# Deferral of the odd-column gated product and its Strassen-like sums in the second up-projection phase (`glu`), with a simplified delay table

A Trainium2 kernel in Tile, reviewed for correctness before it was run.

## The reference

~~~python
import jax, jax.numpy as jnp
from jax import lax
import numpy as np
D_MODEL = 1024
BATCH = 1
SEQ = 512
DEPTH = 1
CHUNK = 64
CONV_WIDTH = D_MODEL // 2
CONV_GROUPS = 8
CONV_K = 3
ATTN_HEADS = 8
HEAD_DIM = 64
ATTN_WIDTH = ATTN_HEADS * HEAD_DIM
N_BRANCH = 2
Q_BLOCK = 128
FFN_HIDDEN = 2816
FFN_CONV_K = 3
EPS = 1e-6
IN_SPLITS = (CONV_WIDTH, CONV_WIDTH, CONV_WIDTH, ATTN_WIDTH, ATTN_WIDTH, ATTN_WIDTH, ATTN_HEADS, N_BRANCH * D_MODEL)
IN_WIDTH = sum(IN_SPLITS)
kernel_name = "hybrid_gated_conv_fox_convffn"
def rms_norm(x, g):
    x32 = x.astype(jnp.float32)
    y = x32 * lax.rsqrt(jnp.mean(x32 * x32, axis=-1, keepdims=True) + EPS)
    return y.astype(x.dtype) * g
def causal_dwconv(x, w):
    K = w.shape[0]
    S = x.shape[1]
    xp = jnp.pad(x, ((0, 0), (K - 1, 0), (0, 0)))
    y = xp[:, K - 1:K - 1 + S, :] * w[K - 1]
    for k in range(K - 1):
        y = y + xp[:, k:k + S, :] * w[k]
    return y
def forgetting_attention(q, k, v, log_f):
    B, S, H, hd = q.shape
    scale = 1.0 / np.sqrt(hd).astype(np.float32)
    F = jnp.cumsum(log_f, axis=1).transpose(0, 2, 1)
    qh = q.transpose(0, 2, 1, 3).astype(jnp.float32) * scale
    kh = k.transpose(0, 2, 1, 3).astype(jnp.float32)
    vh = v.transpose(0, 2, 1, 3).astype(jnp.float32)
    nb = S // Q_BLOCK
    q_blocks = qh.reshape(B, H, nb, Q_BLOCK, hd).transpose(2, 0, 1, 3, 4)
    fq_blocks = F.reshape(B, H, nb, Q_BLOCK).transpose(2, 0, 1, 3)
    k_pos = jnp.arange(S)
    def one_block(args):
        q_blk, fq_blk, i = args
        q_pos = i * Q_BLOCK + jnp.arange(Q_BLOCK)
        s = jnp.einsum('bhqd,bhkd->bhqk', q_blk, kh) + fq_blk[..., None] - F[:, :, None, :]
        s = jnp.where(k_pos[None, :] <= q_pos[:, None], s, -jnp.inf)
        p = jax.nn.softmax(s, axis=-1)
        return jnp.einsum('bhqk,bhkd->bhqd', p, vh)
    o = lax.map(one_block, (q_blocks, fq_blocks, jnp.arange(nb)))
    o = o.transpose(1, 0, 3, 2, 4).reshape(B, S, H * hd)
    return o.astype(q.dtype)
def setup_inputs(seed: int = 0) -> dict:
    key = jax.random.key(seed)
    ks = jax.random.split(key, 16)
    f32 = jnp.float32
    L = DEPTH
    x = jax.random.normal(ks[0], (BATCH, SEQ, D_MODEL), f32)
    norm_mix_g = 1.0 + 0.02 * jax.random.normal(ks[1], (L, D_MODEL), f32)
    w_in = jax.random.normal(ks[2], (L, D_MODEL, IN_WIDTH), f32) * D_MODEL ** -0.5
    b_f = 2.0 + 0.5 * jax.random.normal(ks[3], (L, ATTN_HEADS), f32)
    b_gate = 0.02 * jax.random.normal(ks[4], (L, N_BRANCH * D_MODEL), f32)
    conv_mix_w = jax.random.normal(ks[5], (L, CONV_K, CONV_WIDTH), f32) * CONV_K ** -0.5
    w_out_conv = jax.random.normal(ks[6], (L, CONV_WIDTH, D_MODEL), f32) * CONV_WIDTH ** -0.5
    w_out_attn = jax.random.normal(ks[7], (L, ATTN_WIDTH, D_MODEL), f32) * ATTN_WIDTH ** -0.5
    w_o = jax.random.normal(ks[8], (L, D_MODEL, D_MODEL), f32) * D_MODEL ** -0.5
    norm_ffn_g = 1.0 + 0.02 * jax.random.normal(ks[9], (L, D_MODEL), f32)
    w_up = jax.random.normal(ks[10], (L, D_MODEL, 2 * FFN_HIDDEN), f32) * D_MODEL ** -0.5
    conv_ffn_w = jax.random.normal(ks[11], (L, FFN_CONV_K, 2 * FFN_HIDDEN), f32) * FFN_CONV_K ** -0.5
    w_down = jax.random.normal(ks[12], (L, FFN_HIDDEN, D_MODEL), f32) * FFN_HIDDEN ** -0.5
    norm_f_g = 1.0 + 0.02 * jax.random.normal(ks[13], (D_MODEL,), f32)
    return {"x": x, "norm_mix_g": norm_mix_g, "w_in": w_in, "b_f": b_f, "b_gate": b_gate,
            "conv_mix_w": conv_mix_w, "w_out_conv": w_out_conv, "w_out_attn": w_out_attn,
            "w_o": w_o, "norm_ffn_g": norm_ffn_g, "w_up": w_up, "conv_ffn_w": conv_ffn_w,
            "w_down": w_down, "norm_f_g": norm_f_g}
def reference(x, norm_mix_g, w_in, b_f, b_gate, conv_mix_w, w_out_conv, w_out_attn,
              w_o, norm_ffn_g, w_up, conv_ffn_w, w_down, norm_f_g):
    B, S, _ = x.shape
    split_idx = list(np.cumsum(IN_SPLITS)[:-1])
    for l in range(DEPTH):
        h = rms_norm(x, norm_mix_g[l])
        proj = h @ w_in[l]
        cb, cc, cin, q, k, v, f_logit, g_logit = jnp.split(proj, split_idx, axis=-1)
        u = causal_dwconv(cc * cin, conv_mix_w[l])
        y_conv = (cb * u) @ w_out_conv[l]
        log_f = jax.nn.log_sigmoid((f_logit + b_f[l]).astype(jnp.float32))
        o = forgetting_attention(q.reshape(B, S, ATTN_HEADS, HEAD_DIM),
                                 k.reshape(B, S, ATTN_HEADS, HEAD_DIM),
                                 v.reshape(B, S, ATTN_HEADS, HEAD_DIM), log_f)
        y_attn = o @ w_out_attn[l]
        gates = jax.nn.sigmoid(g_logit + b_gate[l])
        g_conv, g_attn = jnp.split(gates, 2, axis=-1)
        x = x + (g_conv * y_conv + g_attn * y_attn) @ w_o[l]
        h = rms_norm(x, norm_ffn_g[l])
        up = causal_dwconv(h @ w_up[l], conv_ffn_w[l])
        a, b = jnp.split(up, 2, axis=-1)
        x = x + (jax.nn.silu(a) * b) @ w_down[l]
    return rms_norm(x, norm_f_g)
_drawn_inputs = setup_inputs
def setup_inputs(seed=0):
    import zlib
    import numpy as np
    out = dict(_drawn_inputs(seed))
    spreads = {}
    factors = {'norm_mix_g': 2.673, 'b_gate': 8.0, 'norm_ffn_g': 11.562, 'norm_f_g': 7.506}
    for name, (base, spread) in spreads.items():
        noise = np.random.default_rng([zlib.crc32(name.encode()), seed]).standard_normal(out[name].shape)
        drawn = base * np.exp(spread * noise) if base else spread * noise
        out[name] = __import__('jax').numpy.asarray(drawn.astype(out[name].dtype))
    for name, factor in factors.items():
        out[name] = (out[name] * factor).astype(out[name].dtype)
    return out
~~~

## The kernel before

This version passed the check below.

Parts that the change does not touch are left out, as marked.

~~~python
from contextlib import ExitStack
import concourse.bass as bass
import concourse.tile as tile
from concourse import mybir
from concourse.masks import make_identity
from concourse._compat import with_exitstack
F32 = mybir.dt.float32
F32R = mybir.dt.float32r
AF = mybir.ActivationFunctionType
ALU = mybir.AluOpType
P = 128
D = 1024
S = 512
KB = D // P
NT = S // P
H = 8
HD = 64
CW = 512
FFN = 2816
NP = FFN // P
EPS = 1e-6
AHEAD = 3
LOOK = 7
NRAW = {"raw": AHEAD + 1, "rf": 4, "rg": 2}
NWARM = 9
NPP = 4
NCT = 5
BIG = 1e30
PADL, PADR = 16, 120
G1, G2, GF, BG, CM, CF, BF = 0, 8, 16, 24, 40, 52, 184
ME, MO = 185, 186
NV = 187
VW = 4 * HD + H
VB = 4 * HD
VOFF = 64
PADW = {"h": 32, "l": 16}
PHASES = ((0, 12), (12, NP))
NG = 42
NF = 7
STEPS = (
# ... lines 41 to 45 left out
GJ = 2
GATES = tuple(((j, q), (j, q + 1)) for j in range(GJ, KB) for q in (0, 2))
PLAIN = [(m, k) for m in (6, 7) for k in range(*PHASES[1])]
PCUTS = (0, 8, 12, 20)
SUP = ((1, 2, 5), (14, 17))
XF = (26, 0)
UPD = tuple(tuple(((j, q), (j, q + 1)) for j in js for q in (0, 2)) for js in SUP)
DOUBLES = GATES + UPD[0] + STEPS[0] + UPD[1] + STEPS[1]
NU = [len(GATES), len(GATES + UPD[0] + STEPS[0])]
ND = [NU[i] + len(UPD[i]) for i in range(2)]
GROUPS = {"gate": (2, 4, 1), "up0": (2, 4, 1), "up1": (2, 4, 1), 0: (2, (0, 3, 14, 18, 22, 26), 1), 1: (2, 3, 1)}
@with_exitstack
def block_kernel(ctx, tc, xT, vecs, wv, win, wmix, wo, wup, wst, wdp, outT):
    nc = tc.nc
    PSUM = bass.MemoryType.PSUM
    cp = ctx.enter_context(tc.tile_pool(name="cp", bufs=1))
    wp = ctx.enter_context(tc.tile_pool(name="wp", bufs=2))
    ps = ctx.enter_context(tc.tile_pool(name="ps", bufs=1, space=PSUM))
    def keep(ins):
        return tc.keep_in_program_order(ins)
    def bank(i, name):
        return ps.tile([P, S], F32, tag=f"b{i}", name=name)
# ... lines 68 to 73 left out
    vec = cp.tile([P, NV], F32, tag="vec", name="vec")
# ... lines 75 to 77 left out
    ident = cp.tile([P, P], F32, tag="ident", name="ident")
    make_identity(nc, ident)
    ones = cp.tile([P, P], F32, tag="ones", name="ones")
    nc.vector.memset(ones, 1.0)
    tbl = cp.tile([4 * H, 1], F32, tag="tbl", name="tbl")
# ... lines 83 to 130 left out
    def load(upto):
        for k in range(len(raws), min(upto, len(stream) - 1) + 1):
# ... lines 133 to 137 left out
            raw = pools[tag].tile([P, D], F32, tag=tag, name=f"raw_{nm}", bufs=NRAW[tag])
# ... lines 139 to 144 left out
    dr = ctx.enter_context(tc.tile_pool(name="dr", bufs=1, space=bass.MemoryType.DRAM))
    made, todo_bg = {}, []
    def make_forms(n0, n1, key, start=0):
# ... lines 148 to 154 left out
        for g, (a, b) in enumerate(zip(cuts, cuts[1:])):
            m = len(DOUBLES[a]) * P
            f = dr.tile([P, b - a, 4 * m], F32, tag=f"f{a}", name=f"f{a}")
            w = wst[a:b].rearrange("n p c -> p n c")
            x0, x1, x2 = w[:, :, 3 * m : 5 * m], w[:, :, 5 * m : 7 * m], w[:, :, 7 * m : 8 * m]
            for n in range(a, b):
                made[n] = f[:, n - a, :]
            def put(dst, src):
                return lambda: keep(nc.sync.dma_start(dst, src))
            def add(dst, src):
                return lambda: keep(nc.gpsimd.dma_start(dst, src, accum_op=ALU.add))
            f0, f1, f2 = f[:, :, : 2 * m], f[:, :, 2 * m : 3 * m], f[:, :, 3 * m :]
# ... lines 167 to 169 left out
    def slot():
        while todo_bg and todo_bg[0][0] <= make_forms.slot:
            todo_bg.pop(0)[1]()
        make_forms.slot += 1
    def run_later(k, us):
        n = 0
        while n < len(later):
# ... lines 177 to 184 left out
    def flush(banks=None):
        def wanted(w):
            return set(w[2]) & set(banks) if banks is not None else True
        while any(map(wanted, later)):
            n = next(n for n, w in enumerate(later) if banks is None or wanted(w) or w[0] < len(parts))
            with after_split():
                later.pop(n)[3]()
    def flush_only(tags):
        while n := [n for n, w in enumerate(later) if set(w[2]) & set(tags)]:
            with after_split():
                later.pop(n[0])[3]()
    def split(hl=None):
# ... lines 197 to 201 left out
        if hl is None:
            hl = []
            for x in "hl":
                if k == 0:
                    wp.tile([P, PADW[x]], F32, tag=f"pad{x}", name=f"pad_{x}")
                w0 = VOFF if k < KB else 0
                hl.append(wp.tile([P, D], F32R, tag=f"w{x}", name=f"w{x}_{nm}", bufs=2)[:, w0 : w0 + ncol])
# ... lines 209 to 229 left out
        run_later(k, {"u": 1.7, "P": 1.6, "F": 0.75, "i": 3.0, "m": 3.0, "d": 0 if nm == "dp1" else 2.1}.get(nm[0], 3.5))
    def chunk(name, hl=None):
        k = chunk.n
        chunk.n += 1
# ... lines 234 to 264 left out
    ex = cp.tile([P, 2 * NT], F32, tag="ex", name="ex")
# ... lines 266 to 268 left out
    def rstd_col(sums, n, bc, name, root=False):
# ... lines 270 to 276 left out
        ms = cp.tile([P, NT], F32, tag="ms", name=f"ms_{name}", bufs=2)
        if root:
            nc.scalar.activation(ms[:, :n], pc[:, :n], AF.Sqrt, scale=1.0 / D, bias=eps)
            rc = cp.tile([P, NT], F32, tag="rc", name=f"rc_{name}", bufs=2)
# ... lines 281 to 283 left out
        rc = cp.tile([P, NT], F32, tag="rc", name=f"rc_{name}", bufs=2)
# ... lines 285 to 294 left out
    def rstd_sb(pb, name):
        rb = cp.tile([P, S], F32, tag="rb", name=f"rb_{name}")
# ... lines 297 to 299 left out
    abp = ab.enter_context(tc.tile_pool(name="abp", bufs=1))
    abp.tile([P, PADL], F32, tag="pad", name="pad_ab")
    xgh = abp.tile([P, KB, S], F32R, tag="xgh", name="xgh")
    xgl = abp.tile([P, KB, S], F32R, tag="xgl", name="xgl")
    oth = abp.tile([P, 4, S], F32R, tag="oth", name="oth")
    otl = abp.tile([P, 4, S], F32R, tag="otl", name="otl")
    ych = abp.tile([P, 4, S], F32R, tag="ych", name="ych")
    ycl = abp.tile([P, 4, S], F32R, tag="ycl", name="ycl")
    yg = ExitStack()
    yp = yg.enter_context(tc.tile_pool(name="yp", bufs=1))
    xt = yp.tile([P, KB, S], F32, tag="xt", name="xt")
    at = ExitStack()
    ap = at.enter_context(tc.tile_pool(name="ap", bufs=1, side="right"))
    def ct(name):
        return ap.tile([P, S], F32, tag="ct", name=name, bufs=NCT)
    strip = ap.tile([P, S], F32, tag="strip", name="strip")
# ... lines 316 to 325 left out
    v2 = ap.tile([P, NT, 4, 2, 2, HD], F32R, tag="v2", name="v2")
    QB = [ap.tile([P, 2, S], F32R, tag=f"qb{i}", name=f"qb{i}") for i in range(2)]
    KBt = [ap.tile([P, 2, S], F32R, tag=f"kb{i}", name=f"kb{i}") for i in range(2)]
# ... lines 329 to 333 left out
    def load_x(kb, cs=slice(0, S)):
        if kb == len(xs):
            if kb % 2 == 0:
                if kb == 4:
                    ap.tile([P, S], F32, tag="pp", name="pp_", bufs=NPP)
                    ap.tile([P, 4], F32, tag="m", name="m_", bufs=6)
                load_x.t = ap.tile([P, 2, S], F32, tag="qt" if kb < 4 else "ka", name=f"xs{kb}", bufs=2)
# ... lines 341 to 352 left out
    def square_x(kb):
# ... lines 354 to 356 left out
        sq = ap.tile([P, S], F32, tag="pp", name=f"sq{kb}", bufs=NPP)
# ... lines 358 to 419 left out
    AUX = (HD, 0)
# ... lines 421 to 425 left out
    QT, KA = {}, {}
    def put_f(dst, f0, eng):
        eng.dma_start(dst.bitcast(F32), fr[f0 : f0 + H + 1 : H, :].bitcast(F32))
    def evac_qk(pr, isq):
        def f(p):
# ... lines 431 to 436 left out
            a = ap.tile([P, 2, S], F32R, tag="qt" if isq else "ka", name=f"a_{nm}", bufs=2)
# ... lines 438 to 481 left out
    PT, PA = {}, {}
    KR = (HD + 4, P)
    def scores(pr, e, qb):
# ... lines 485 to 492 left out
        m = ap.tile([P, 4], F32, tag="m", name=f"m{pr}{e}{qb}", bufs=6)
# ... lines 494 to 496 left out
        pt = ap.tile([P, S], F32, tag="pp", name=f"pp{pr}{e}{qb}", bufs=NPP)
# ... lines 498 to 503 left out
    def transp(pr, e, qb):
        n = (qb + 1) * P
        half, r = qb // 2, qb % 2
        if r == 0:
            PT[pr, e, half] = [
                ap.tile([P, 2 * half + 2, 2 * P], F32R, tag=f"pt{x}{half}", name=f"pt{x}{pr}{e}{half}", bufs=2)
# ... lines 510 to 521 left out
    def attend(pr, half):
# ... lines 523 to 534 left out
        oc = ap.tile([P, 2 * P], F32, tag="oc", name=f"oc{pr}{half}")
# ... lines 536 to 548 left out
    fr = ap.tile([4 * H, S], F32R, tag="fr", name="fr")
    zn = ap.tile([P, NT, 4, H], F32, tag="zn", name="zn")
# ... lines 551 to 555 left out
    z, e, o = (ap.tile([n, S], F32, tag="pp", name=nm, bufs=NPP) for nm in ("fz", "fe", "fo"))
    def forget():
# ... lines 558 to 562 left out
        nc.vector.tensor_sub(z, z, e)
        nc.gpsimd.memset(o, 1.0)
        nc.vector.tensor_tensor_scan(e, o, z, 0.0, op0=ALU.mult, op1=ALU.add)
    def forget_rows():
        hi = ap.tile([n, S], F32R, tag="ct", name="fh", bufs=NCT)
        nc.scalar.activation(hi, e, AF.Copy)
        nc.vector.tensor_sub(e, e, hi.bitcast(F32))
        nc.vector.tensor_scalar_mul(e, e, mo)
        nc.vector.scalar_tensor_tensor(fr, hi.bitcast(F32), me, e, op0=ALU.mult, op1=ALU.add)
    def evac_v(g, t):
        p = (pa, pb)[g][t]
        src = p[:, : 4 * HD].rearrange("p (a b c) -> p a b c", a=2, b=2)
        pr = slice(2 * g, 2 * g + 2)
        for e in range(2):
            nc.scalar.activation(v2[:, t, pr, e, e, :], src[:, :, e, :], AF.Copy, scale=rc1[:, t : t + 1])
            nc.vector.scalar_tensor_tensor(
                v2[:, t, pr, e, 1 - e, :], src[:, :, e, :], rc1[:, t : t + 1],
                v2.bitcast(F32)[:, t, pr, e, e, :], op0=ALU.mult, op1=ALU.subtract,
            )
    for t in (0, 1):
# ... lines 583 to 607 left out
    for q in range(4):
        nc.gpsimd.dma_start(xt[:, 2 * q : 2 * q + 2, :], xT[:, 2 * q : 2 * q + 2, :])
    xq = xt.rearrange("p (q b) (h c) -> p q (b h) c", b=2, h=2)
    def x_scale(q):
        def f():
            for kb in (2 * q, 2 * q + 1):
                nc.scalar.activation(xt[:, kb, :], xt[:, kb, :], AF.Copy, scale=col(G1 + kb))
        return f
    def x_sums(qs):
        b11, b12, b21, b22 = (xq[:, qs, i, :] for i in range(4))
        def f():
            nc.vector.tensor_sub(b11, b11, b12)
            nc.vector.tensor_sub(b12, b22, b12)
        def g():
            nc.vector.scalar_tensor_tensor(b22, b11, -1.0, b22, op0=ALU.mult, op1=ALU.subtract)
            nc.vector.scalar_tensor_tensor(b21, b22, -1.0, b21, op0=ALU.mult, op1=ALU.subtract)
        return f, g
    k = len(parts) + 2
    for q in (0, 2):
        f, g = x_sums(slice(q, q + 2))
        for i in (q, q + 1):
            later.append((k + i - q, 0, (("q", i),), x_scale(i)))
        later.append((k + 2, 1.4, (("q", q),), f))
        later.append((k + 3, 1.5, (("q", q),), g))
        k += 4
    fill = []
# ... lines 634 to 642 left out
    LT, LA = 3, 5
    n = len(units)
    make_forms(0, len(GATES), "gate")
    for i in range(n + LA):
# ... lines 647 to 654 left out
        if 0 <= i - LA < n:
            pr, e, qb = units[i - LA]
            if e == 1 and qb % 2 == 1:
                attend(pr, qb // 2)
    assert not todo_bg
    at.close()
    halves_of = "p (h c) -> p h c"
    PROD = (
        (1, 0, 2, 0), (2, 1, 0, 0), (6, 2, 0, 1), (0, 6, 1, 0), (3, 3, 1, 1), (5, 4, 2, 1), (4, 5, 3, 0),
    )
    th = [slice(0, 2 * P), slice(2 * P, S)]
    def split_next():
        if len(parts) == chunk.n and stream[chunk.n][0] not in ("dp1", "dp2"):
            split()
    open_ = {}
    def seven(doubles, n0, sets, operand, done=None, of="q", tick=False):
        todo, wants = [], {}
        for n, d in enumerate(doubles):
            for kind in "PF":
                prods = []
                for s_, (i, q) in enumerate(d):
                    for f, g, b, h in PROD:
                        if (f < 3) == (kind == "P"):
# ... lines 678 to 681 left out
        users = [{(i, b) for _, i, _, b, _ in prods} for _, prods in todo]
        for n, (name, prods) in enumerate(todo):
            if tick and name[0] == "P":
                slot()
            wh, wl = chunk(name)
# ... lines 687 to 690 left out
            for c, i, (xh, xl), b, h in prods:
                if i not in open_:
                    flush(sets[i])
                    open_[i] = [bank(x, f"dn{n0}{i}{x}") for x in sets[i]]
                cs = slice(c * P, (c + 1) * P)
                out.append((
                    open_[i][b][:, th[h]], (i, b), wh[:, cs], wl[:, cs], xh, xl,
# ... lines 698 to 706 left out
    xp = ctx.enter_context(tc.tile_pool(name="xp", bufs=1, side="right"))
    xm = xp.tile([P, KB, S], F32, tag="x1", name="xm")
    xth = xp.tile([P, KB, S], F32R, tag="x1h", name="xth")
    xtl = xp.tile([P, KB * S + PADR], F32R, tag="x1l", name="xtl")[:, : KB * S]
# ... lines 711 to 713 left out
    hp = hg.enter_context(tc.tile_pool(name="hp", bufs=1, side="right"))
    mh = hp.tile([P, KB, S], F32R, tag="mh", name="mh")
    ml = hp.tile([P, KB, S], F32R, tag="ml", name="ml")
    for i in range(2):
        hp.tile([P, S], F32, tag="sq", name=f"sq2_{i}_", bufs=2)
    mg = ExitStack()
    mp = mg.enter_context(tc.tile_pool(name="mp", bufs=1, side="right"))
# ... lines 721 to 725 left out
    def evac_gate(idx, dst):
        def f(p):
            g = mt(f"g{idx}")
            nc.vector.tensor_mul(g, p, rb1)
            nc.scalar.activation(g, g, AF.Sigmoid, bias=col(BG + idx))
            dst.append(g)
        return f
    def x_split(q):
        def f():
            nc.scalar.activation(xqh[:, q], xq[:, q], AF.Copy)
            nc.vector.tensor_sub(xql[:, q], xq[:, q], xqh.bitcast(F32)[:, q])
        return f
    k = [c[0] for c in stream].index("mix0")
    for q in range(4):
        later.append((k + q // 2, 1.25, (("q", q),), x_split(q)))
    def gate_form(q, g):
        if g < 3:
# ... lines 743 to 745 left out
        return xqh[:, q, i], xql[:, q, i]
    def gate_pair(j, gs):
        def done(i, banks, ids):
            p23, p45, p16, p7 = banks[0], banks[1], banks[2], banks[3][:, th[0]]
            t = {}
            def z1():
                t["z"] = mt(f"gz{j}")
                nc.scalar.activation(t["z"][:, th[0]], p16[:, th[0]], AF.Copy)
                nc.vector.tensor_add(t["z"][:, th[1]], p16[:, th[1]], t["z"][:, th[0]])
            def m1():
                gs.append(mt(f"ga{j}"))
                nc.vector.tensor_add(gs[0], p23, t["z"])
            def u3():
                t["u"] = mt(f"gu{j}")[:, : 2 * P]
                nc.vector.tensor_add(t["u"], p7, t["z"][:, th[1]])
                nc.vector.tensor_add(gs[0][:, th[1]], p45[:, th[1]], gs[0][:, th[1]])
            def m2():
                gs.append(mt(f"gb{j}"))
                nc.vector.tensor_add(
                    gs[1].rearrange(halves_of, h=2), p45.rearrange(halves_of, h=2),
                    t["u"].unsqueeze(1).to_broadcast([P, 2, 2 * P]),
                )
            def fin(n):
                def f():
                    g = gs[n]
                    nc.vector.tensor_mul(g, g, rb1)
                    nc.scalar.activation(g, g, AF.Sigmoid, bias=col(BG + 8 * n + j), scale=(1.0, -1.0)[n])
                return f
            for f, us, x in ((z1, 0.42, 2), (m1, 0.7, 0), (u3, 0.85, 3), (m2, 0.7, 1), (fin(0), 0.7, None), (fin(1), 0.7, None)):
                later.append((0, us, () if x is None else (ids[x],), f))
        return done
    make_forms(NU[0], ND[0], "up0")
    for j in range(KB):
        gs = []
        for _ in range(3):
            slot()
        if j == KB - 1:
            assert mt.n == 3 * KB
            x1 = xm
            nc.gpsimd.dma_start(x1[:, :4, :], xT[:, :4, :])
        if j == 0:
            evac_gate(0, gs)(gp[0])
            evac_gate(8, gs)(gp[1])
        elif j < GJ:
            run_all(proj(20 + j, f"ga{j}", evac_gate(j, gs), acc))
            run_all(proj(28 + j, f"gb{j}", evac_gate(8 + j, gs), acc))
        else:
            if j == GJ:
                acc = ring(3, 4, 2, 7)
            seven(GATES[2 * (j - GJ) : 2 * (j - GJ) + 2], 2 * (j - GJ), {j: (0, 1, 5, 6)}, gate_form, done=gate_pair(j, gs))
        wh, wl = chunk(f"mix{j}")
        yc, ya = acc(f"yc{j}"), acc(f"ya{j}")
        for pp, hh, ll, o in ((yc, ych, ycl, 0), (ya, oth, otl, 4)):
            for k in range(4):
                ks = slice((o + k) * P, (o + k + 1) * P)
                mm3(pp, wh[:, ks], wl[:, ks], hh[:, k, :], ll[:, k, :], k == 0, k == 3)
        if j >= GJ:
            split_next()
            flush()
        a, b = gs
        nc.vector.tensor_mul(a, a, yc)
        nc.vector.tensor_mul(b, b, ya)
        nc.gpsimd.tensor_add(a, a, b)
        nc.scalar.activation(mh[:, j, :], a, AF.Copy)
        nc.vector.tensor_sub(ml[:, j, :], a, mh.bitcast(F32)[:, j, :])
    assert not todo_bg
    mg.close()
    nc.gpsimd.dma_start(x1[:, 4:, :], xT[:, 4:, :])
    yg.close()
    ab.close()
    gx = ctx.enter_context(tc.tile_pool(name="gx", bufs=1))
    gx.tile([P, PADL], F32, tag="pad", name="pad_g")
    gh = gx.tile([P, NG, 2 * P], F32R, tag="gh", name="gh")
    gl = gx.tile([P, NG, 2 * P], F32R, tag="gl", name="gl")
    x1h = xp.tile([P, KB, S], F32R, tag="x1h", name="x1h")
    x1l = xp.tile([P, KB * S + PADR], F32R, tag="x1l", name="x1l")[:, : KB * S]
    x1l = x1l.rearrange("p (a b) -> p a b", b=S)
    acc = ring(0, 1, 5, 6, 3, 4, 2, 7)
    ssq2 = xp.tile([P, S], F32, tag="ssq", name="ssq2")
    def square_into(ssq, x, first, pool, name):
        if first:
            nc.scalar.activation(ssq, x, AF.Square)
        else:
            sq = pool.tile([P, S], F32, tag="sq", name=name, bufs=2)
            nc.scalar.activation(sq, x, AF.Square)
            nc.gpsimd.tensor_add(ssq, ssq, sq)
    def lead(names, xh, xl, mid=None, late=None):
        w = [chunk(n) for n in names]
        p = [acc(f"p_{n}") for n in names]
        def part(i, kbs):
            for kb in kbs:
                ks = slice(kb * P, (kb + 1) * P)
                mm3(p[i], w[i][0][:, ks], w[i][1][:, ks], xh[:, kb, :], xl[:, kb, :], kb == 0, kb == KB - 1)
        part(0, range(KB - 1))
# ... lines 840 to 847 left out
    def block(name, xh, xl, lead=False):
        wh, wl = chunk(name)
        q = acc(f"p_{name}")
        for kb in range(KB):
            ks = slice(kb * P, (kb + 1) * P)
            if lead and kb < 2:
                if kb:
                    passes([
                        (q[:, cs], 0, wh[:, b], wl[:, b], xh[:, a, cs], xl[:, a, cs], True, False)
                        for a, b in enumerate((slice(0, P), ks)) for cs in halves
                    ], 4)
                continue
            mm3(q, wh[:, ks], wl[:, ks], xh[:, kb, :], xl[:, kb, :], kb == 0, kb == KB - 1)
        return q
    ys = dr.tile([4, P, 4, 2 * P], F32, tag="ys", name="ys")
    def up_forms(q, ph):
        y = (gx if ph or q % 2 else hp).tile([P, 4, 2 * P], F32, tag="y", name=f"y{ph}{q}")
        b11, b12, b21, b22 = (y[:, i, :] for i in range(4))
        fs = slice(XF[ph] + 4 * q, XF[ph] + 4 * q + 4)
        def scale():
            for b in range(2):
                kb = 2 * q + b
                nc.scalar.activation(
                    y[:, 2 * b : 2 * b + 2, :], x1[:, kb, :].rearrange(halves_of, h=2), AF.Copy, scale=col(G2 + kb)
                )
            nc.vector.tensor_sub(b11, b11, b12)
            nc.vector.tensor_sub(b12, b22, b12)
        def sums():
            nc.vector.scalar_tensor_tensor(b22, b11, -1.0, b22, op0=ALU.mult, op1=ALU.subtract)
            nc.vector.scalar_tensor_tensor(b21, b22, -1.0, b21, op0=ALU.mult, op1=ALU.subtract)
        def parts_of():
            nc.scalar.activation(gh[:, fs, :], y, AF.Copy)
            if not ph:
                keep(nc.scalar.dma_start(ys[q], y))
            nc.vector.tensor_sub(gl[:, fs, :], y, gh.bitcast(F32)[:, fs, :])
            if ph and q < 3:
                up_forms(q + 1, ph)
        if ph:
            keep(nc.sync.dma_start(y, ys[q]))
            due = [c[0] for c in stream].index(f"F{ND[0] + len(STEPS[0]) - 2}") + q
            later.append((due, 0.85, (("x", q),), parts_of))
            return
        for f, us in ((scale, 0.85), (sums, 0.85), (parts_of, 1.25)):
            later.append((0, us, (("x", q),), f))
    def up_form(ph, q, g):
        if g < 3:
            kb, hs = (2 * q, 2 * q + 1, 2 * q + 1)[g], th[(0, 0, 1)[g]]
            return x1h[:, kb, hs], x1l[:, kb, hs]
        n = XF[ph] + 4 * q + (0, 3, 1, 2)[g - 3]
        return gh[:, n, :], gl[:, n, :]
    po = None
    make_forms(ND[0], ND[0] + len(STEPS[0]), 0)
    make_forms(NU[1], ND[1], "up1", 20)
    for j in range(KB):
# ... lines 902 to 905 left out
        nc.vector.tensor_add(x1[:, j, :], p, x1[:, j, :])
        nc.scalar.activation(x1h[:, j, :], x1[:, j, :], AF.Copy, scale=col(G2 + j))
        nc.vector.scalar_tensor_tensor(
            x1l[:, j, :], x1[:, j, :], col(G2 + j), x1h.bitcast(F32)[:, j, :],
            op0=ALU.mult, op1=ALU.subtract,
        )
        square_into(ssq2, x1[:, j, :], j == 0, hp, f"sq2_{j}")
# ... lines 913 to 915 left out
    fp = ctx.enter_context(tc.tile_pool(name="fp", bufs=1))
    pools["rf"] = fp
    def turns(*ids):
        st = list(ids)
# ... lines 920 to 925 left out
    USETS = dict.fromkeys(SUP[1], (2, 3, 4, 5)) | {1: (2, 3, 4, 5), 2: (6, 7, 0, 1), 5: (6, 7, 0, 1)}
    ssq3 = xp.tile([P, S], F32, tag="ssq", name="ssq3")
    def place(ph, q):
        return (16, 24, 32, 0, 8)[q - PHASES[1][0] // 2] if ph else q * NF
    def up(j, ph, rb2, pu=None):
        uu = []
        def tap(i, z):
            u = fp.tile([P, S], F32, tag="fu", name=f"fu{j}{i}", bufs=3)
            taps(u, z, CF + 3 * (2 * j + i))
            uu.append(u)
        if j in SUP[ph]:
            c = 2 * SUP[ph].index(j)
            slot()
            seven(
                UPD[ph][c : c + 2], NU[ph] + c, {j: USETS[j]}, lambda q, g: up_form(ph, q, g), of="x",
                done=lambda i, banks, ids: merge(ph, j, banks, ids, rb2, tap, uu),
            )
            slot()
            return
        evacs = []
        for i in range(2):
            slot()
            p = pu[i] if pu else block(f"up{2 * j + i}", x1h, x1l, True)
            if i and j + 1 == PHASES[ph][1]:
                split_next()
                split()
                flush_only((("e",),))
            z = [None]
            def mul(i=i, p=p, z=z):
                z[0] = fp.tile([P, S], F32, tag="fz", name=f"fz{j}{i}", bufs=4)
                nc.vector.tensor_mul(z[0], p, rb2)
            evac = [(0.7, mul), (1.4, lambda i=i, z=z: tap(i, z[0]))]
            if i:
                evac.append((0, lambda: glu(ph, j, uu)))
            if any(("e",) in w[2] for w in later):
                later.extend((0, us, (("e",), acc.last) if x == 0 else (("e",),), f) for x, (us, f) in enumerate(evac))
            else:
                for _, f in evac:
                    f()
    def merge(ph, j, banks, ids, rb2, tap, uu):
        p23, p45, p16, p7 = banks[0], banks[1], banks[2], banks[3][:, th[0]]
        t, gs = {}, []
        def tile_of(nm):
            return fp.tile([P, S], F32, tag="fz", name=f"{nm}{j}", bufs=4)
        def z1():
            t["z"] = tile_of("uz")
            nc.scalar.activation(t["z"][:, th[0]], p16[:, th[0]], AF.Copy)
            nc.vector.tensor_add(t["z"][:, th[1]], p16[:, th[1]], t["z"][:, th[0]])
        def m1():
            gs.append(tile_of("ua"))
            nc.vector.tensor_add(gs[0], p23, t["z"])
        def u3():
            t["u"] = tile_of("uu")[:, : 2 * P]
            nc.vector.tensor_add(t["u"], p7, t["z"][:, th[1]])
            nc.vector.tensor_add(gs[0][:, th[1]], p45[:, th[1]], gs[0][:, th[1]])
        def m2():
            gs.append(tile_of("ub"))
            nc.vector.tensor_add(
                gs[1].rearrange(halves_of, h=2), p45.rearrange(halves_of, h=2),
                t["u"].unsqueeze(1).to_broadcast([P, 2, 2 * P]),
            )
        def fin(n):
            def f():
                g = gs[n]
                nc.vector.scalar_tensor_tensor(g, g, (1.0, -1.0)[n], rb2, op0=ALU.mult, op1=ALU.mult)
            return f
        ev = ("e",)
        for f, us, x in (
            (z1, 0.42, 2), (m1, 0.7, 0), (u3, 0.85, 3), (m2, 0.7, 1),
            (fin(0), 0.7, None), (lambda: tap(0, gs[0]), 1.4, None),
            (fin(1), 0.7, None), (lambda: tap(1, gs[1]), 1.4, None),
            (lambda: glu(ph, j, uu), 0, None),
        ):
            later.append((0, us, (ev,) if x is None else (ev, ids[x]), f))
    def glu(ph, j, uu):
        a, b = uu
        q, k = j // 2, len(parts) - 1
        g0 = place(ph, q)
        with tc.issue_after(order["hi"]) if j + 1 == PHASES[ph][1] else ExitStack():
            nc.scalar.activation(a, a, AF.Silu)
        if j % 2 == 0:
            ge = glu.even = fp.tile([P, 2, 2 * P], F32, tag="ge", name=f"ge{q}", bufs=2)
            keep(nc.gpsimd.tensor_mul(ge, a.rearrange(halves_of, h=2), b.rearrange(halves_of, h=2)))
            return
        flush_only([("q", x) for x in range(q)])
        ge = glu.even
        go = fp.tile([P, 6, 2 * P], F32, tag="gr", name=f"go{q}")
        def mul(eng):
            return eng.tensor_mul(go[:, 0:2, :], a.rearrange(halves_of, h=2), b.rearrange(halves_of, h=2))
        if j + 1 < PHASES[ph][1]:
            keep(mul(nc.vector if ph and j + 1 in SUP[ph] else nc.gpsimd))
        else:
            later.append((k + 3, 0.7, (("q", q),), lambda: mul(nc.vector)))
        b11, b12 = ge[:, 0, :], ge[:, 1, :]
        b21, b22, t1, t2, t3, t4 = (go[:, i, :] for i in range(6))
        def t13():
            nc.vector.tensor_sub(t1, b11, b12)
            nc.vector.tensor_sub(t3, b22, b12)
        def t24():
            nc.vector.scalar_tensor_tensor(t2, t1, -1.0, b22, op0=ALU.mult, op1=ALU.subtract)
            nc.vector.scalar_tensor_tensor(t4, t2, -1.0, b21, op0=ALU.mult, op1=ALU.subtract)
        def hl(src, gs):
            def f():
                nc.scalar.activation(gh[:, gs, :], src, AF.Copy)
                nc.vector.tensor_sub(gl[:, gs, :], src, gh.bitcast(F32)[:, gs, :])
            return f
        d = (4, 5, 6) if j + 1 == PHASES[ph][1] else (2, 3, 6) if j in SUP[1] else (2, 3, 4)
        w = [(d[0], 0.85, t13), (d[0], 0.85, t24), (d[1], 0.7, hl(ge[:, : 1 + ph, :], slice(g0, g0 + 1 + NF * ph, NF)))]
        w += [(d[x > 0 and 2 or 1], 0.7, hl(go[:, x : x + 2, :], slice(g0 + 1 + x, g0 + 3 + x))) for x in (0, 4, 2)]
        at = next((x for x, i in enumerate(later) if ("e",) in i[2]), len(later))
        later[at:at] = [(k + n, us, (("q", q),), f) for n, us, f in w]
        if j == NP - 1:
            src = gh.bitcast(F32)[: 4 * H, g0 + 1, :1]
            later.append((k + 10, 0, (), lambda: nc.scalar.activation(tbl, src, AF.Sqrt, scale=0.0, bias=eps[: 4 * H])))
    def combine(ph, i, banks, ids):
        m1, m2 = x1[:, 2 * i, :], x1[:, 2 * i + 1, :]
        p23, p45, p16, p7 = banks[0], banks[1], banks[2], banks[3][:, th[0]]
        t = {}
        def z1():
            t["z"] = fp.tile([P, S], F32, tag="fz", name=f"cz{ph}{i}", bufs=4)
            nc.scalar.activation(t["z"][:, th[0]], p16[:, th[0]], AF.Copy)
            nc.vector.tensor_add(t["z"][:, th[1]], p16[:, th[1]], t["z"][:, th[0]])
        def a1():
            nc.vector.tensor_add(m1, p23, m1)
        def u3():
            t["u"] = fp.tile([P, S], F32, tag="fz", name=f"cu{ph}{i}", bufs=4)[:, : 2 * P]
            nc.vector.tensor_add(t["u"], p7, t["z"][:, th[1]])
            nc.vector.tensor_add(m1[:, th[1]], p45[:, th[1]], m1[:, th[1]])
        def a2():
            nc.vector.tensor_sub(m2, m2, p45)
        def a3():
            nc.vector.tensor_add(m1, m1, t["z"])
        def a4():
            m2h = m2.rearrange(halves_of, h=2)
            nc.vector.tensor_sub(m2h, m2h, t["u"].unsqueeze(1).to_broadcast([P, 2, 2 * P]))
        for f, us, x in ((z1, 0.42, 2), (a1, 0.7, 0), (u3, 0.85, 3), (a2, 0.7, 1), (a3, 0.7, None), (a4, 0.7, None)):
            later.append((0, us, () if x is None else ids if x == 3 else (ids[x],), f))
        if ph == 1:
            first = [c[0] for c in stream].index(f"F{len(DOUBLES) - 2}") if i != 1 else 0
            for m in (2 * i, 2 * i + 1):
                later.append((first, 0.8, (), lambda m=m: final_square(m)))
    def final_square(m):
        y = x1[:, m, :]
        if final_square.first:
            final_square.first = False
            nc.scalar.activation(ssq3, y, AF.Square)
        else:
            sq = fp.tile([P, S], F32, tag="fu", name=f"sq3_{m}", bufs=3)
            nc.scalar.activation(sq, y, AF.Square)
            nc.vector.tensor_add(ssq3, ssq3, sq)
        nc.scalar.activation(y, y, AF.Copy, scale=col(GF + m))
    final_square.first = True
    X, Y = (6, 7, 0, 1), (2, 3, 4, 5)
    for ph, (j0, j1) in enumerate(PHASES):
        if ph:
            acc = turns(*(6, 7, 0, 1) * 4)
            make_forms(ND[1], len(DOUBLES), ph)
        for j in range(j0, j1):
            pu = None
# ... lines 1085 to 1092 left out
        if not ph:
            up_forms(0, 1)
        flush_only((("e",),))
        seven(
            STEPS[ph], ND[ph], ({0: X, 1: Y, 3: X, 2: Y}, {0: X, 1: Y, 2: Y})[ph],
            lambda q, g: (gh[:, place(ph, q) + g, :], gl[:, place(ph, q) + g, :]),
            done=lambda i, banks, ids: combine(ph, i, banks, ids), tick=True,
        )
        assert not todo_bg
    where = {}
    def fetch(c, hl=None):
        a, b = PCUTS[c], PCUTS[c + 1]
        w = chunk(f"dp{c}", hl)
        for n, mk in enumerate(PLAIN[a:b]):
            where[mk] = [x[:, n * P : (n + 1) * P] for x in w]
    SLOT = ((0, NF), (1, 2))
    kall = range(*PHASES[1])
    def plain(m, t, ks, p, opens, closes):
        for k in ks:
            wh, wl = where[m, k]
            g = place(1, k // 2) + SLOT[k % 2][t]
            mm3(p, wh, wl, gh[:, g, :], gl[:, g, :], opens and k == kall[0], closes and k == kall[-1])
    m6 = KB - 2
    fetch(0)
    wx = fp.tile([P, 6, 2 * P], F32R, tag="gr", name="wx").rearrange("p a b -> p (a b)")
# ... lines 1118 to 1122 left out
    def plain7(m, t, ks):
        plain(m6 + m, t, ks, pd[t][m], m == 0 or t == 1, m == 1 or t == 1)
    identr = fp.tile([P, P], F32R, tag="identr", name="identr")
    nc.scalar.activation(identr, ident, AF.Copy)
    y_last = x1[:, KB - 1, halves[1]]
    yhl = fp.tile([P, 2, 2 * P], F32R, tag="fz", name="yhl", bufs=4)
    nc.scalar.activation(yhl[:, 0, :], y_last, AF.Copy)
    nc.vector.tensor_sub(yhl[:, 1, :], y_last, yhl.bitcast(F32)[:, 0, :])
    def fin_sum(t, m):
        y = x1[:, m6 + m, halves[t]]
        if t == m == 1:
            sq = fp.tile([P, S], F32, tag="fu", name=f"sq3_{m}{t}", bufs=3)[:, : S // 2]
            nc.scalar.activation(sq, pd[t][m], AF.Square)
            nc.scalar.activation(y, pd[t][m], AF.Copy, scale=col(GF + m6 + m))
            return sq
        nc.vector.tensor_add(y, pd[t][m], y)
        sq = fp.tile([P, S], F32, tag="fu", name=f"sq3_{m}{t}", bufs=3)[:, : S // 2]
        nc.scalar.activation(sq, y, AF.Square)
        nc.scalar.activation(y, y, AF.Copy, scale=col(GF + m6 + m))
        return sq
    def fin_col(t, sqs):
# ... lines 1144 to 1146 left out
    def fin_out(t, rc):
        hs = halves[t]
        pb = rstd_bc(rc, 2, (1, 5)[t], f"n3{t}")[:, : S // 2]
        for g, (a, b) in enumerate(((0, 1), (1, 3), (3, 5), (5, 7), (7, 8))):
            y = x1[:, a:b, hs]
            nc.vector.tensor_mul(y, y, pb.unsqueeze(1).to_broadcast([P, b - a, S // 2]))
            keep((nc.sync, nc.scalar)[g % 2].dma_start(outT[:, a:b, hs], y))
    def warm_on(n):
        for i in range(n):
            keep(nc.tensor.matmul(warm_to, gh[:, i, :P], gl[:, i, :], start=True, stop=True))
    warm_to = bank(2, "warm_to")[:, : 2 * P]
    for m in range(2):
# ... lines 1159 to 1174 left out
_INS = ["xT", "vecs", "wv", "win", "wmix", "wo", "wup", "wst", "wdp"]
_OUTS = [((P, KB, S), "float32")]
def _layout(i):
# ... lines 1178 to 1195 left out
    cf = taps(i["conv_ffn_w"][0])
    cf = np.stack([cf[:, :NP], cf[:, NP:]], axis=2)
    vecs[:, CF : CF + 132] = cf.reshape(P, 132)
    for g, (me, mo) in enumerate(((1, 0), (0, 1), (-1, 0), (0, -1))):
        vecs[g * H : (g + 1) * H, BF] = i["b_f"][0]
        vecs[g * H : (g + 1) * H, ME] = me
# ... lines 1202 to 1209 left out
    wup = blocks(i["w_up"][0])
    wup = np.stack([wup[:NP], wup[NP:]], axis=1).reshape(2 * NP, P, D)
    wdn = blocks(i["w_down"][0]).reshape(KB, P, NP, P)
    wga = blocks(wi[:, o + H :]).reshape(2, KB, P, KB, P).transpose(1, 0, 2, 3, 4).reshape(2 * KB, P, KB, P)
    wst = []
    wu4 = wup.reshape(2 * NP, P, KB, P)
    for w4, d in [(wga, d) for d in GATES] + [(wu4, d) for d in UPD[0]] + [(wdn, d) for d in STEPS[0]] + [(wu4, d) for d in UPD[1]] + [(wdn, d) for d in STEPS[1]]:
        def pick(*which):
# ... lines 1218 to 1236 left out
def kernel(**inputs):
# ... lines 1238 to 1245 left out
    for name in _INS:
        a = _np.ascontiguousarray(laid[name])
        arrays[f"in_{name}_dram"] = a
        args.append(nc.dram_tensor(f"in_{name}_dram", a.shape, _mybir.dt.from_np(a.dtype), kind="ExternalInput").ap())
    for i, (shape, dtype) in enumerate(_OUTS):
        dt = _mybir.dt.from_np(_np.dtype(dtype))
        args.append(nc.dram_tensor(f"out_{i}_dram", shape, dt, kind="ExternalOutput").ap())
# ... lines 1253 to 1258 left out
~~~

## The change

After a column of the up-projection made by `seven`, the `later` queue carries a long evacuation backlog. The next odd column's `glu` would then force the previous pair's splits out in one burst through `flush_only`. The change wraps that flush, the product into `go` and the sums into a closure `sums`. In phase 1 it queues the closure one split later for the column two after a `SUP` column, and calls it at once everywhere else. The special delay `(2, 3, 6)` for `SUP` columns is then dropped.

~~~diff
--- before.py
+++ after.py
@@ -1006,38 +1006,43 @@
         if j % 2 == 0:
             ge = glu.even = fp.tile([P, 2, 2 * P], F32, tag="ge", name=f"ge{q}", bufs=2)
             keep(nc.gpsimd.tensor_mul(ge, a.rearrange(halves_of, h=2), b.rearrange(halves_of, h=2)))
             return
-        flush_only([("q", x) for x in range(q)])
         ge = glu.even
-        go = fp.tile([P, 6, 2 * P], F32, tag="gr", name=f"go{q}")
-        def mul(eng):
-            return eng.tensor_mul(go[:, 0:2, :], a.rearrange(halves_of, h=2), b.rearrange(halves_of, h=2))
-        if j + 1 < PHASES[ph][1]:
-            keep(mul(nc.vector if ph and j + 1 in SUP[ph] else nc.gpsimd))
+        def sums():
+            flush_only([("q", x) for x in range(q)])
+            go = fp.tile([P, 6, 2 * P], F32, tag="gr", name=f"go{q}")
+            def mul(eng):
+                return eng.tensor_mul(go[:, 0:2, :], a.rearrange(halves_of, h=2), b.rearrange(halves_of, h=2))
+            if j + 1 < PHASES[ph][1]:
+                keep(mul(nc.vector if ph and j + 1 in SUP[ph] else nc.gpsimd))
+            else:
+                later.append((k + 3, 0.7, (("q", q),), lambda: mul(nc.vector)))
+            b11, b12 = ge[:, 0, :], ge[:, 1, :]
+            b21, b22, t1, t2, t3, t4 = (go[:, i, :] for i in range(6))
+            def t13():
+                nc.vector.tensor_sub(t1, b11, b12)
+                nc.vector.tensor_sub(t3, b22, b12)
+            def t24():
+                nc.vector.scalar_tensor_tensor(t2, t1, -1.0, b22, op0=ALU.mult, op1=ALU.subtract)
+                nc.vector.scalar_tensor_tensor(t4, t2, -1.0, b21, op0=ALU.mult, op1=ALU.subtract)
+            def hl(src, gs):
+                def f():
+                    nc.scalar.activation(gh[:, gs, :], src, AF.Copy)
+                    nc.vector.tensor_sub(gl[:, gs, :], src, gh.bitcast(F32)[:, gs, :])
+                return f
+            d = (2, 3, 4) if j + 1 < PHASES[ph][1] else (4, 5, 6)
+            w = [(d[0], 0.85, t13), (d[0], 0.85, t24), (d[1], 0.7, hl(ge[:, : 1 + ph, :], slice(g0, g0 + 1 + NF * ph, NF)))]
+            w += [(d[x > 0 and 2 or 1], 0.7, hl(go[:, x : x + 2, :], slice(g0 + 1 + x, g0 + 3 + x))) for x in (0, 4, 2)]
+            at = next((x for x, i in enumerate(later) if ("e",) in i[2]), len(later))
+            later[at:at] = [(k + n, us, (("q", q),), f) for n, us, f in w]
+            if j == NP - 1:
+                src = gh.bitcast(F32)[: 4 * H, g0 + 1, :1]
+                later.append((k + 10, 0, (), lambda: nc.scalar.activation(tbl, src, AF.Sqrt, scale=0.0, bias=eps[: 4 * H])))
+        if ph and j - 2 in SUP[ph]:
+            later.append((k + 1, 0.7, (("q", q),), sums))
         else:
-            later.append((k + 3, 0.7, (("q", q),), lambda: mul(nc.vector)))
-        b11, b12 = ge[:, 0, :], ge[:, 1, :]
-        b21, b22, t1, t2, t3, t4 = (go[:, i, :] for i in range(6))
-        def t13():
-            nc.vector.tensor_sub(t1, b11, b12)
-            nc.vector.tensor_sub(t3, b22, b12)
-        def t24():
-            nc.vector.scalar_tensor_tensor(t2, t1, -1.0, b22, op0=ALU.mult, op1=ALU.subtract)
-            nc.vector.scalar_tensor_tensor(t4, t2, -1.0, b21, op0=ALU.mult, op1=ALU.subtract)
-        def hl(src, gs):
-            def f():
-                nc.scalar.activation(gh[:, gs, :], src, AF.Copy)
-                nc.vector.tensor_sub(gl[:, gs, :], src, gh.bitcast(F32)[:, gs, :])
-            return f
-        d = (4, 5, 6) if j + 1 == PHASES[ph][1] else (2, 3, 6) if j in SUP[1] else (2, 3, 4)
-        w = [(d[0], 0.85, t13), (d[0], 0.85, t24), (d[1], 0.7, hl(ge[:, : 1 + ph, :], slice(g0, g0 + 1 + NF * ph, NF)))]
-        w += [(d[x > 0 and 2 or 1], 0.7, hl(go[:, x : x + 2, :], slice(g0 + 1 + x, g0 + 3 + x))) for x in (0, 4, 2)]
-        at = next((x for x, i in enumerate(later) if ("e",) in i[2]), len(later))
-        later[at:at] = [(k + n, us, (("q", q),), f) for n, us, f in w]
-        if j == NP - 1:
-            src = gh.bitcast(F32)[: 4 * H, g0 + 1, :1]
-            later.append((k + 10, 0, (), lambda: nc.scalar.activation(tbl, src, AF.Sqrt, scale=0.0, bias=eps[: 4 * H])))
+            sums()
     def combine(ph, i, banks, ids):
         m1, m2 = x1[:, 2 * i, :], x1[:, 2 * i + 1, :]
         p23, p45, p16, p7 = banks[0], banks[1], banks[2], banks[3][:, th[0]]
         t = {}
~~~

## The check

The check is the build for the chip, then a run in the instruction-level simulator with its race detector on. The run must end, and the outputs must be finite and agree with the reference within bounds. The ways it can end:

A. it passes
B. a data race: two accesses to the same memory (SBUF, PSUM or DRAM) that nothing orders, a PSUM bank conflict among them
C. a semaphore race: a wait that different increments can meet, or an increment or clear that is not ordered with a wait and can change what the wait sees
D. deadlock or hang: instructions wait on each other for ever, whether the build finds the cycle, the simulator stops, or the run times out
E. NaN or inf turns up in an output or on the way
F. wrong values: finite, but they differ from the reference by more than the check allows
G. a read of memory that was never written or still holds another tile's data, or an access out of bounds
H. the build refuses the kernel: no space, an operand or instruction that the hardware rules do not allow, or a check of the builder such as low-precision accumulation
I. the chip stops the program with an error

## The review, before the run

**Which trips change.** Phase 1 runs j = 12..21 with `SUP[1] = (14, 17)`. The test `ph and j - 2 in SUP[ph]` holds for j = 16 and 19. j = 16 is even and has already returned, so only j = 19 (q = 9) is deferred. The new `d` differs only for j = 17, whose last two splits move from k+6 to k+4.

**Closure and indices: safe.** `ge`, `a`, `b`, `k`, `g0`, `q` are locals of that `glu` call, so the later overwrite of `glu.even` does no harm. `place(1, 9)` is 0, which overlaps the x forms at `XF[1] = 0`. Those are last read by the matmuls of j = 17, traced well before.

**`gr`, one buffer: safe.** `glu(21)` runs `flush_only` over q < 10, which runs `sums` of q = 9. That call first flushes q = 8, and the `while` re-evaluates the list, so the queued pieces of q = 9 also run before `go10`.

**`ge`, two buffers.** `ge10` reuses the slot of `ge8`. The readers of `ge8` can now be traced after `ge10` is written, but they do not depend on `ge10`, so this alone is not a cycle.

**`fu`, three buffers: the doubtful place.** The inputs of `sums` are `fu190` and `fu191`, tagged `"fu"` with `bufs=3`. Previously the product read them inside `glu(19)`. Now they stay live until `sums` runs, so what can run in between matters.

- After j = 17, `merge` appends 6.87 us of `("e",)` work. Each plain block adds 0.7 + 1.4 = 2.1 us. The pieces of q = 7 and q = 8 are inserted in front of the e entries.
- `turns(*(6, 7, 0, 1) * 4)` reuses a bank after four blocks. The bank flush at block (20,0) forces only up to the multiply of (18,0), and the one at (21,1) only up to the multiply of (19,1).
- The evacuation work of j = 17 to 19 is about 15.3 us. `sums` is likely to run after tap(20,0), tap(20,1) and `glu(20)`.
- `later.append((k + 1, 0.7, (("q", q),), sums))` puts `sums` at the tail, behind the queued pieces of q = 8, and the e entries have due 0. `run_later` must respect list order, because a zero-cost `glu` depends on its taps. `flush_only((("e",),))` at j = 21 skips `sums`, which has no e tag. The first forced caller is `glu(21)`.

The traced order is therefore likely tap(20,0), tap(20,1), `glu(20)`, then `sums` of q = 9. With three slots holding `fu190`, `fu191` and `fu200`, the first write of `fu201` needs `fu190` or `fu191` released. Both are read by the `go9` product. That product is `keep(mul(... nc.gpsimd))`, because 20 < 22 and 20 is not in `SUP[1]`.

`glu(20)` has already issued `keep(nc.gpsimd.tensor_mul(ge, ...))`, which reads `fu201`. Kept program order on GpSimd puts `go9` after `ge10`. The cycle is: `fu201` waits for `go9`, `go9` waits for `ge10`, and `ge10` waits for `fu201`. Freedom to reorder cannot break it, since both products are kept on the same queue.

**What could rescue it.** The bodies of `run_later`, `chunk` and `turns` are not shown. If more work drains per block than the budgets suggest, `sums` could land before (20,1) is queued and the kernel would pass.

**Numerics, races, PSUM: safe.** The arithmetic is unchanged, Tile orders the accesses from their tiles, and no bank assignment changed. All parts of q = 9 are still written before `STEPS[1]` reads them.

The least trusted place is the deferred read of `a` and `b` against `fu` with `bufs=3`.

A 0.17, B 0.01, C 0.01, D 0.74, E 0.01, F 0.02, G 0.02, H 0.02, I 0.00

Forecast: D

## The result

The version deadlocked.

~~~text
DeadlockException: Deadlock detected!
Tile fu201_8126 (needed by I-8127, InstActivation from kernel.py::453) is waiting for a slot of tag 'fu' of pool 'fp' (bufs=3); all of that tag's slots are held by fu190_7922, fu191_7989, fu200_8057.
Tile wh_P36_8394 (needed by I-8396, InstActivation from kernel.py::217) is waiting for a slot of tag 'wh' of pool 'wp' (bufs=2); all of that tag's slots are held by wh_F35_8364, wh_P35_8340.
If the tiles on a line above must be live at the same time, raise bufs= for their tag or give some of them another tag.
  line 1258, in kernel: with _tile.TileContext(nc) as tc:
~~~

## The repair

A later version passed the same check. Against the failing version:

~~~diff
--- before.py
+++ after.py
@@ -1033,19 +1033,19 @@
             d = (2, 3, 4) if j + 1 < PHASES[ph][1] else (4, 5, 6)
             w = [(d[0], 0.85, t13), (d[0], 0.85, t24), (d[1], 0.7, hl(ge[:, : 1 + ph, :], slice(g0, g0 + 1 + NF * ph, NF)))]
             w += [(d[x > 0 and 2 or 1], 0.7, hl(go[:, x : x + 2, :], slice(g0 + 1 + x, g0 + 3 + x))) for x in (0, 4, 2)]
             at = next((x for x, i in enumerate(later) if ("e",) in i[2]), len(later))
             later[at:at] = [(k + n, us, (("q", q),), f) for n, us, f in w]
             if j == NP - 1:
                 src = gh.bitcast(F32)[: 4 * H, g0 + 1, :1]
                 later.append((k + 10, 0, (), lambda: nc.scalar.activation(tbl, src, AF.Sqrt, scale=0.0, bias=eps[: 4 * H])))
         if ph and j - 2 in SUP[ph]:
-            later.append((k + 1, 0.7, (("q", q),), sums))
+            later.insert(0, (k + 1, 0, (("q", q),), sums))
         else:
             sums()
     def combine(ph, i, banks, ids):
         m1, m2 = x1[:, 2 * i, :], x1[:, 2 * i + 1, :]
         p23, p45, p16, p7 = banks[0], banks[1], banks[2], banks[3][:, th[0]]
         t = {}
         def z1():
             t["z"] = fp.tile([P, S], F32, tag="fz", name=f"cz{ph}{i}", bufs=4)
             nc.scalar.activation(t["z"][:, th[0]], p16[:, th[0]], AF.Copy)
~~~

## Why

**The lines.** The fault is one queue entry together with a pool size. The entry is `later.append((k + 1, 0.7, (("q", q),), sums))`. The pool is `u = fp.tile([P, S], F32, tag="fu", name=f"fu{j}{i}", bufs=3)`. `sums` holds the product of `a` and `b` into `go[:, 0:2, :]`, and `a`, `b` are the column's two `fu` tiles.

**Which trip.** The test `ph and j - 2 in SUP[ph]` with `SUP[1] = (14, 17)` gives j = 16 and 19. j = 16 is even and has returned earlier. So only j = 19 (q = 9) is deferred, and its tiles are `fu190` and `fu191`.

**Code order.**
- The taps of j = 19 write `fu190` and `fu191`, and `glu(19)` appends `sums` at the tail.
- Pieces of q = 8, 0.7 us each, already stand in the queue, against the 1.7 us given to a "u" split. So the taps of j = 20 are traced ahead of `sums`.
- The traced order is then: tap of `fu200`, tap of `fu201`, `glu(20)` with its kept GpSimd product into `ge10`, and only then the product of q = 9.

**The wait.** Before the change, the q = 9 product stood in `glu(19)`, ahead of `fu201` in the code. Now it stands behind.
- `fu201` needs one of the three slots. The message names their holders: `fu190`, `fu191`, `fu200`.
- `fu190` and `fu191` are released only after all their readers, the last of which is the q = 9 product.
- That product is `keep(mul(... nc.gpsimd))`, since 20 < 22 and 20 is not in `SUP[1]`. It stays behind the kept `ge10` product on the same engine.
- The `ge10` product reads `fu201`. It is also the reader that would release `fu200`.

So `fu201` waits for the q = 9 product, which waits for the `ge10` product, which waits for `fu201`. The first line of the tool's message shows the slot side of this. The GpSimd side comes from the `keep` calls.

The second line, `wh_P36` waiting on `wh_F35` and `wh_P35`, has higher instruction numbers and is weight-split work. It reads best as later work that piled up behind the stop. Its exact path is not settled.

**The repair.** `later.insert(0, (k + 1, 0, (("q", q),), sums))` puts `sums` at the head and sets its cost from 0.7 to 0. It now stands ahead of the pieces of q = 8 that are still queued. The q = 9 product can then be traced before the first write of `fu201` and before the `ge10` product, so the readers of `fu190` and `fu191` precede the tile that needs their slot. This is a cure: the order itself changed and no check was turned off. Whether the head position alone or the zero cost alone would do is not run.

**Not involved.** The closure itself, the captured `k`, `g0`, `ge`, and the shorter table `d = (2, 3, 4) if ... else (4, 5, 6)` all remain in the passing version.

**Not settled.** Most of the body of `run_later` is among the lines left out, so the exact split at which `sums` ran is inferred. One form of the tool's hint, a fourth `fu` buffer, would give `fu201` a slot while `fu190` and `fu191` live. It is not run, and it would cost a further 2 KiB per partition.

## On a chip

The build stops with the exception, so no program reaches the chip. If the same waits were emitted as semaphores, they could not be met and the kernel would be expected to hang: the Trainium skill, "Debugging Trainium Hangs", names an unsatisfiable set of dependencies or semaphore waits among the things that a hang usually indicates. This rests on that page and on the cycle read from the code; no chip run is shown.

## The review in hindsight

The review chose D and named the tile and the three holders that the message then showed, and also the cycle through GpSimd, which the message does not print. The deciding step was to ask what the deferred closure reads, instead of what it writes: "Now they stay live until `sums` runs, so what can run in between matters." It then counted the work, 6.87 us plus four blocks of 2.1 us, about 15.3 us. It placed both taps of j = 20 and `glu(20)` ahead of the tail entry.

The second needed step was noticing that both products are `keep`-ed on GpSimd. Without that edge the scheduler might have pulled the q = 9 product forward. The review also reduced the deferral to one trip, j = 19, before tracing. It cleared `ge` because the readers of `ge8` do not depend on `ge10`, and `gr` by the order of the flush in `glu(21)`. The second stuck tile, `wh_P36`, was not foreseen, but the explanation does not need it.

## What to carry to other kernels

When a statement is moved into a deferred closure, list every tile it reads and count how many tiles of the same tag are first written before the closure now runs; if that count plus the live ones exceeds `bufs`, look for a wait cycle. Check which instructions are pinned in program order on the closure's engine, because a pinned earlier instruction that needs the new tile can close the cycle. In a work queue, the insertion position helps decide trace order, so an append behind a backlog can put the releasing reader after the tile that needs its slot.
